# A change to a kernel

A Trainium2 kernel in raw Bass. Each change is traced through the code before it is run; then its result is given, and at the end why.

## The inputs

From the reference program:

~~~python
D_MODEL = 1024
BATCH = 1
SEQ = 256
DEPTH = 1
LRU_WIDTH = 512
LRU_BLOCKS = 8
LRU_BLOCK_DIM = LRU_WIDTH // LRU_BLOCKS
LRU_C = 8.0
CONV_WIDTH = 4
GDN_HEADS = 4
GDN_DK = 128
GDN_DV = 128
GDN_CHUNK = 64
SB_HEADS = 8
SB_DH = 64
SB_BLOCK = 128
GLA_HEADS = 4
GLA_DK = 128
GLA_DV = 128
GLA_GATE_RANK = 16
GLA_TAU = 16.0
GLA_CHUNK = 16
N_BRANCHES = 4
BRANCH_WIDTH = 512
N_EXPERTS = 16
N_GROUPS = 4
EXPERTS_PER_GROUP = N_EXPERTS // N_GROUPS
TOP_K = 2
D_EXPERT = 512
LN_EPS = 1e-5
NORM_EPS = 1e-6
DN_ALPHA = (2 * DEPTH) ** 0.25
DN_BETA = (8 * DEPTH) ** -0.25
IN_SPLITS = (
    LRU_WIDTH,
    3 * GDN_HEADS * GDN_DK,
    GDN_HEADS,
    GDN_HEADS,
    GDN_HEADS * GDN_DV,
    3 * SB_HEADS * SB_DH,
    GLA_HEADS * (2 * GLA_DK + GLA_DV),
    GLA_GATE_RANK,
    GLA_HEADS * GLA_DV,
    N_BRANCHES * D_MODEL,
)
D_IN = sum(IN_SPLITS)
_first_inputs = first_inputs
_narrow_inputs = first_inputs
DEPTH_2 = 2
N_MIXERS = 2
N_LAYERS_A = (DEPTH_2 + 1) // 2
def setup_inputs(seed=0):
    out = dict(first_inputs(seed))
    for name, value in second_inputs(seed + 1).items():
        if name != "x":
            out[name + "_2"] = value
    return out
def setup_inputs(seed=0):
    import zlib
    import numpy as np
    out = dict(_drawn_inputs(seed))
    spreads = {}
    factors = {'ada_b_2': 6.74,
     'pre_norm_2': 7.525,
     'post_norm_2': 8.0,
     'diff_lambda_2': 8.0,
     'diff_subln_2': 8.0}
    for name, (base, spread) in spreads.items():
        noise = np.random.default_rng([zlib.crc32(name.encode()), seed]).standard_normal(out[name].shape)
        drawn = base * np.exp(spread * noise) if base else spread * noise
        out[name] = __import__('jax').numpy.asarray(drawn.astype(out[name].dtype))
    for name, factor in factors.items():
        out[name] = (out[name] * factor).astype(out[name].dtype)
    return out
~~~

## The kernel

This version passes the check below. Parts that the changes do not touch are left out, as marked.

~~~python
import math
from collections import Counter
from contextlib import ExitStack
import numpy as np
import concourse.bass as bass
from concourse import mybir
F32 = mybir.dt.float32
I32 = mybir.dt.int32
F32R = mybir.dt.float32r
ALU = mybir.AluOpType
ACT = mybir.ActivationFunctionType
AX = mybir.AxisListType
S = 256
D = 1024
DT = D // 128
LRU, BRANCH, HEADS = 512, 512, 4
EXPERTS, D_EXPERT = 16, 512
GROUPS, IN_GROUP = 4, 4
# ... lines 19 to 22 left out
A_IN, DIFF_IN = 1736, 3072
# ... lines 24 to 28 left out
R = 6
UNIT = 2048
# ... lines 31 to 47 left out
BRANCH_ORDER = [0, 2, 3, 1]
PROJ_UNITS = {"a": 2, "b": 8, "c": 6, "d": 8}
STEPS = [("proj", w, u) for w in "abcd" for u in range(PROJ_UNITS[w])]
def _put(after, steps):
    k = STEPS.index(after) + 1
    STEPS[k:k] = steps
PROJ = list(STEPS)
WHOLE = 2
# ... lines 56 to 60 left out
_put(PROJ[6], [("b_conv", 1), ("b_conv", 2)])
_put(PROJ[7], [("b_conv", 3), ("b_conv", 4)])
_put(PROJ[8], [("b_conv", 5), ("b_conv", 6), ("b_silu", 0)])
_put(PROJ[9], [("b_conv", 7), ("a_gates",)])
_put(PROJ[10], [("b_conv", 8), ("b_silu", 1)])
_put(PROJ[11], [("a_mult", 0)])
_put(PROJ[12], [("a_mult", 1)])
_put(PROJ[13], [("b_conv", 9), ("b_conv", 10)])
_put(PROJ[14], [("a_scan",)])
_put(PROJ[15], [("b_conv", 11)])
_put(PROJ[16], [("b_silu", 2)])
_put(PROJ[18], [("b_norm",)])
for p in range(WHOLE, len(PROJ)):
    _put(("cols",) if p == 3 else PROJ[p - 2], [("split", p)])
for n in reversed(range(EARLY_ADA)):
    _put([s for s in STEPS if s[0] == "proj"][2 + n * 16 // EARLY_ADA], [("ada", n)])
def _weave(steps, tiles):
    out, put = [], 0
    for n, s in enumerate(steps):
# ... lines 80 to 84 left out
_MERGE = [("merge", k) for k in range(4 * DT)]
_put(("split", 23), [("c_z", 0)])
STEPS.append(_MERGE[0])
for hp in range(4):
    if hp < 3:
        STEPS.append(("c_z", hp + 1))
    STEPS += [("c_cum", hp)] + _MERGE[2 * hp + 1:min(2 * hp + 3, 8)] + [("c_out", hp)]
STEPS += [("d_gate",), ("b_pre",)] + [("ada", n, 1) for n in range(NEXT_ADA)]
STEPS += [_MERGE[8], _MERGE[9], ("d_attn",), _MERGE[10], ("d_intra",)]
STEPS += _weave([("d_chunk", c) for c in range(16)], _MERGE[11:14])
STEPS += [("d_end",), _MERGE[14], _MERGE[15], ("b_rows",), ("b_decay",), _MERGE[16], _MERGE[17], ("b_kk",), _MERGE[18],
          ("b_nat",), _MERGE[19]]
# ... lines 97 to 103 stand in the diff
        return w[k % 8 * 128:k % 8 * 128 + 128, k // 8 * 2048:k // 8 * 2048 + 2048].rearrange("(t p) n -> p t n", p=128), 1, 2048
    return w[(k - 32) * 256:(k - 32) * 256 + 256, 8192:9216].rearrange("(t p) n -> p t n", p=128), 2, 1024
def expert_units():
    out = []
    for s in range(RUNS + 1):
# ... lines 109 to 113 left out
def weight_loads(A):
    out = []
    def cols(w, c0, n):
# ... lines 117 to 123 left out
        out.append((w[r0:r0 + n, :].rearrange("(t p) n -> p t n", p=p), m, w.shape[1], p))
    def square(w):
        for r in range(0, D, 256):
            rows(w, r, 256)
    w_in, w_branch = A["w_in"][0], A["w_branch"][0]
# ... lines 129 to 135 stand in the diff
    for step, *which in STEPS:
        if step == "proj":
# ... lines 138 to 154 stand in the diff
            if half:
                mix = "dsa" if layer == 0 else "diff"
                marks["attention", layer] = len(out)
                cols(A[mix + "_w_in_2"][0], 0, A_IN if layer == 0 else DIFF_IN)
                if layer == 0:
                    for n in range(NEXT_ADA, ADA_UNITS):
                        ada(1, n)
                square(A[mix + "_w_out_2"][0])
            marks[layer, half] = len(out)
            g, u, d = (A["ffn_w_%s_2" % k][layer][half] for k in ("gate", "up", "down"))
            for c in range(0, D_FF, 256):
                c = min(c, D_FF - 256)
                cols(g, c, 256)
                cols(u, c, 256)
                rows(d, c, 256)
    return out, marks
class Line:
    def __init__(self, eng, sem, own):
        self.eng, self.sem, self.own = eng, sem, own
# ... lines 174 to 179 left out
    def tell(self, ins, name, n=1):
        self.sent[name] += n
        ins.then_inc(self.sem(name), n)
    def see(self, name, k=1):
        self.seen[name] += k
        self.eng.wait_ge(self.sem(name), self.seen[name])
# ... lines 186 to 188 left out
def build(nc, A, out):
    ctx = ExitStack()
    sems = {}
    def sem(name):
        if name not in sems:
            sems[name] = ctx.enter_context(nc.semaphore("s_" + name))
        return sems[name]
    def buf(name, *shape, dt=F32, ctx=ctx):
        return ctx.enter_context(nc.sbuf_tensor(name, list(shape), dt))
    loads, marks = weight_loads(A)
    moe = marks["moe"]
    split_no = {}
    expert_at = {u: moe + k for k, u in enumerate(expert_units())}
# ... lines 202 to 208 stand in the diff
        split_no[first + 3], split_no[first + 4], split_no[first + 2] = k + 2, k + 3, k + 4
    lo_at = {n: 2 * (k + 1) for n, k in split_no.items()}
    def lo_wait(eng, n, r=0, back=0):
        eng.wait_ge(sem("w_lo"), r * 12 + (lo_at[n] - back))
    def is_wide(n):
        return any(a <= n < a + k and (n - a) % 3 < 2 for a, k in split_runs)
# ... lines 215 to 219 left out
    def quad_ends(layer, k):
        return sum(len(QUAD_UNITS[QUADS[l][j]]) for l, j in DRAINS[:DRAINS.index((layer, k)) + 1])
    with ctx:
        merged = buf("merged", 128, DT, S)
        m0 = ExitStack()
        w_lo = buf("w_lo", 128, R, UNIT, dt=F32R, ctx=m0)
        m0.close()
        ring = buf("ring", 128, R, UNIT)
        m0 = ExitStack()
        xm_hi = buf("xm_hi", 128, DT, S, dt=F32R, ctx=m0)
        buf("xT_place", 128, DT, S, ctx=m0)
        wm_hi = buf("wm_hi", 128, 2, UNIT, dt=F32R, ctx=m0)
        m0.close()
        xs = buf("xs", 128, 2, D)
        m0 = ExitStack()
        rows_lo = buf("rows_lo", 128, 2, DT, 128, dt=F32R, ctx=m0)
        rows_hi = buf("rows_hi", 128, 2, DT, 128, dt=F32R, ctx=m0)
        m0.close()
        xT = buf("xT", 128, DT, S)
        rowbc = buf("rowbc", 128, 4, D)
# ... lines 240 to 243 left out
        wr = buf("wr", 128, DT, 16)
        router_bias = buf("router_bias", 128, 16)
        ada_row = buf("ada_row", 128, 512)
        cols = buf("cols", 128, 128)
# ... lines 248 to 252 left out
        P = ctx.enter_context(nc.psum_tensor("P", [128, 8, 512], F32))
        m0 = ExitStack()
# ... lines 255 to 261 left out
        parity = buf("parity", 128, 2, ctx=m0)
        small = buf("small", 128, 128, ctx=m0)
        wsm = buf("wsm", 128, DT, 24, ctx=m0)
        lrT = buf("lrT", 16, S, ctx=m0)
        wup = buf("wup", 16, 512, ctx=m0)
# ... lines 267 to 272 stand in the diff
        m1 = ExitStack()
        sb_q = buf("sb_q", 128, 4, S, ctx=m1)
        sb_k = buf("sb_k", 128, 4, S, ctx=m1)
        sb_v = buf("sb_v", 128, 2, 512, ctx=m1)
        gl_q = buf("gl_q", 128, 4, S, ctx=m1)
        gl_k = buf("gl_k", 128, 4, S, ctx=m1)
        m2 = ExitStack()
        wsm_parts = buf("wsm_parts", 128, 2, DT, 40, dt=F32R, ctx=m2)
        m2.close()
        gl_v = buf("gl_v", 128, 2, 512, ctx=m1)
        m2 = ExitStack()
# ... lines 284 to 289 left out
        xm_lo = buf("xm_lo", 128, DT, S, dt=F32R, ctx=m2)
        a_i, a_t, nsq = yT[1], yT[3], merged
        m2.close()
        m2 = ExitStack()
        c_zs = buf("c_zs", 128, 2, 2, 384, ctx=m2)
        c_e = buf("c_e", 128, 2, 2, 384, ctx=m2)
        c_sp = buf("c_sp", 128, 2, 2, 384, ctx=m2)
        c_w = buf("c_w", 128, 2, 2, 384, ctx=m2)
        m2.close()
        m2 = ExitStack()
# ... lines 300 to 326 stand in the diff
        m0 = ExitStack()
        hid = buf("hid", 128, 2, S, ctx=m0)
        hid_hi = buf("hid_hi", 128, 4, S, dt=F32R, ctx=m0)
        hid_lo = buf("hid_lo", 128, 4, S, dt=F32R, ctx=m0)
        x_parts = buf("x_parts", 128, 2, DT, S, dt=F32R, ctx=m0)
# ... lines 332 to 335 left out
        m1 = ExitStack()
        w_hi = buf("w_hi", 128, R, UNIT, dt=F32R, ctx=m1)
        rt = buf("rt", 128, 16, 32, ctx=m1)
        sc = buf("sc", 128, 32, ctx=m1)
        comb = buf("comb", 128, 32, ctx=m1)
        iota_i = buf("iota_i", 128, SLOTS, dt=I32, ctx=m1)
        slot_no = buf("slot_no", 128, SLOTS, ctx=m1)
        own_no = buf("own_no", 128, TILES, ctx=m1)
        srt = buf("srt", 128, 64, ctx=m1)
        tile_group = buf("tile_group", 128, 8, dt=I32, ctx=m1)
        to_slot = buf("to_slot", 128, 2, SLOTS, dt=F32R, ctx=m1)
        to_token = buf("to_token", 128, TILES, S, dt=F32R, ctx=m1)
        slot_diag = buf("slot_diag", 128, 2, 128, ctx=m1)
        own_w = buf("own_w", 128, 2, IN_GROUP, ctx=m1)
        run_w = buf("run_w", 128, RUNS, ctx=m1)
        y_hi = buf("y_hi", 128, D, dt=F32R, ctx=m1)
        y_lo = buf("y_lo", 128, D, dt=F32R, ctx=m1)
        m1.close()
        m1 = ExitStack()
        m2 = ExitStack()
# ... lines 356 to 364 left out
        m2 = ExitStack()
        buf("w_hi_again", 128, R, UNIT, ctx=m2)
        proj = buf("proj", 128, 2, DIFF_IN, ctx=m2)
# ... lines 368 to 400 left out
        def _(sp):
            for i in range(2):
                sp.dma_start(xs[:, i, :], A["x"][0][i * 128:i * 128 + 128, :]).then_inc(sem("x_rest" if i else "x_here"), 16)
# ... lines 404 to 418 left out
            for n, load in enumerate(loads):
                if n >= R:
                    sp.wait_ge(sem(after_unit[n - R][0]), after_unit[n - R][1])
# ... lines 422 to 424 left out
                if moe <= n < moe + len(expert_at):
                    sp.dma_start(ring[:, n % R, :], expert_source(*load)).then_inc(sem("unit%d" % (n % R)), 16)
                    continue
                src, m, k, p = load
                sp.dma_start(ring[0:p, n % R, 0:m * k].rearrange("p (m k) -> p m k", k=k), src)\
                  .then_inc(sem("unit%d" % (n % R)), 16)
            for i in range(2):
                sp.wait_ge(sem("x_final"), i + 1)
                sp.dma_start(out[0][i * 128:i * 128 + 128, :], xs[:, i, :]).then_inc(sem("stored"), 16)
            sp.wait_ge(sem("stored"), 32)
        @block.gpsimd
        def _(pool):
# ... lines 437 to 440 left out
            def load(dst, src, name, **kw):
                pool.dma_start(dst, src, **kw).then_inc(sem(name), 16)
# ... lines 443 to 507 left out
            def store_quad(layer, k):
                rows, p = raw_rows(layer, QUADS[layer][k])
                pool.wait_ge(sem("ada_out"), DRAINS.index((layer, k)) + 1)
                pool.dma_start(rows, ada_row[0:p:32, :]).then_inc(sem("ada_stored"), 16)
            def load_modr(layer):
                pool.wait_ge(sem("ada_stored"), 16 * (1 + DRAINS.index((layer, ADA_QUADS - 1))))
                load(modr[:, layer, :], mod_raw[layer].rearrange("(p q) -> p q", q=128), "modr_here")
            def store_mod(layer):
                g.see("modr")
                pool.dma_start(mod[layer].rearrange("(p q) -> p q", q=128), modr[:, layer, :]).then_inc(sem("mod_stored"), 16)
                pool.wait_ge(sem("mod_stored"), 16 * (layer + 1))
# ... lines 519 to 529 stand in the diff
            g.done(pool.iota(iota_i[:, 0:TILES], [[128, TILES]], 0, channel_multiplier=1))
            g.done(pool.tensor_copy(own_no[:, :], iota_i[:, 0:TILES]))
            g.mark("masks")
            for k in range(EARLY, ADA_QUADS):
                store_quad(0, k)
            load_modr(0)
            load(adab[:, :, :], A["ada_b_2"].rearrange("l (p q) -> p l q", q=128), "modr_here")
            store_mod(0)
            def mod_row(layer, k):
                return mod[layer][k * D:k * D + D]
            def load_pre(n):
# ... lines 541 to 545 left out
                load(pre_scale, mod_row(layer, 3 * sub + 1).partition_broadcast(128), "pre_here")
                load(pre_rows[:, 1, :], A["pre_norm_2"][layer][sub].partition_broadcast(128), "pre_here")
                g.see("pre_scaled")
                load(pre_shift, mod_row(layer, 3 * sub).partition_broadcast(1), "shift_here")
            load_pre(0)
            for n in range(6):
                layer, sub = n // 3, n % 3
                g.see("post_free")
                load(rowbc[:, 0, :], A["post_norm_2"][layer][sub].partition_broadcast(128), "post_here")
                load(rowbc[:, 1, :], mod_row(layer, 3 * sub + 2).partition_broadcast(128), "post_here")
# ... lines 556 to 564 left out
        def _(pe):
            t = Line(pe, sem, "pe")
            unit = [0]
            def take(ahead=0):
                n = unit[0]
                unit[0] += 1
                pe.wait_ge(sem("unit%d" % (n % R)), 16 * (n // R + 1))
                return ring[:, n % R, :]
            def mm(o, l, r, start=True, stop=True, **kw):
                return pe.matmul(o, l, r, start=start, stop=stop, **kw)
            def mm3(o, l, r, start, stop):
                mm(o, l[0], r[0], start, False)
                mm(o, l[0], r[1], False, False)
                return mm(o, l[1], r[0], False, stop)
            def turn_tile(i, ready=None, src=xs, bank=2):
                if ready:
                    t.see(ready)
                for b in range(2):
                    for k in range(4):
                        o = P[:, bank + 2 * b + i, k * 128:k * 128 + 128]
                        x = pe.transpose(o, src[:, i, (4 * b + k) * 128:(4 * b + k + 1) * 128], ident[:, :])
                    t.tell(x, "xt_psum%d" % b)
            def turn_normed(n, i):
# ... lines 588 to 596 left out
                t.see("turnable")
                for b in range(2):
                    for k in range(4):
                        c = (4 * b + k) * 128
                        x = mm(P[:, turn_bank(n) + 2 * i + b, k * 128:k * 128 + 128], h[:, i, c:c + 128], ident[:, :], start=False,
                               skip_group_check=True)
                    t.tell(x, "xt_psum%d" % b)
# ... lines 604 to 625 stand in the diff
                for k in range(2):
                    x = part(2, last[0], k, 1)
                t.tell(x, "unit_used")
                part(3, last[1], 0, 1)
                turn_first()
                t.tell(part(3, last[1], 1, 1), name)
            def proj_bank():
                k = t.sent["proj"]
                if k >= 2:
                    pe.wait_ge(sem("proj_out"), k - 1)
                return k % 2
            def whole_unit():
                w = take().rearrange("p (m n) -> p m n", n=256)
                for c in range(2):
                    bank = proj_bank()
                    for d in range(DT):
                        x = mm(P[:, bank, 0:S], w[:, d, c * 128:c * 128 + 128], xT[:, d, :], start=d == 0, stop=d == DT - 1)
                    t.tell(x, "proj")
            def split_unit(p, rows):
                n = unit[0]
                unit[0] += 1
                lo_wait(pe, n)
                w = [part.rearrange("p (m n) -> p m n", n=256) for part in (wm_hi[:, p % 2, :], w_lo[:, n % R, :])]
                for k in range(2):
                    bank, r = proj_bank(), slice(k * 128, k * 128 + 128)
                    for d in range(DT):
                        if rows:
                            x = mm3(P[:, bank, 0:256], (xm_hi[:, d, r], xm_lo[:, d, r]), [part[:, d, :] for part in w],
                                    start=d == 0, stop=d == DT - 1)
                        else:
                            x = mm3(P[:, bank, 0:S], [part[:, d, r] for part in w], (xm_hi[:, d, :], xm_lo[:, d, :]),
                                    start=d == 0, stop=d == DT - 1)
                    t.tell(x, "proj")
# ... lines 659 to 695 left out
            def p_c_z(hp):
                if hp == 0:
                    t.see("a_done")
                    pe.wait_ge(sem("b_rs"), 1)
                    pe.wait_ge(sem("proj_out"), 2 * sum(PROJ_UNITS[w] for w in "abc"))
# ... lines 701 to 729 left out
            def p_d_attn():
                t.see("d_q")
                pe.wait_ge(sem("y2"), 4)
                pe.wait_ge(sem("ada_out"), DRAINS.index((1, 0)) + 1)
# ... lines 734 to 810 left out
            def p_b_xy(lv, half):
# ... lines 812 to 814 left out
                for u in range(4 * half, 4 * half + 4):
                    o = slice((u % 4) * 128, (u % 4) * 128 + 128)
# ... lines 817 to 820 left out
            def p_b_uw():
                t.see("b_dve")
                for u in range(8):
                    o = slice((u % 4) * 128, (u % 4) * 128 + 128)
                    mm(P[:, 2 + u // 4, o], b_XT[:, u, :], b_vb[:, u, :])
                    x = mm(P[:, 4 + u // 4, o], b_kbg[:, u, :], b_XT[:, u, :])
                t.tell(x, "b_uw")
# ... lines 828 to 836 left out
            def p_b_o(c):
                i, b = c // 2, 64 * (c % 2)
                r = slice(b, b + 64)
# ... lines 840 to 844 left out
                for hh in range(4):
                    u = 4 * i + hh
                    o = P[:, 6 + hh // 2, (hh % 2) * S + c * 64:(hh % 2) * S + c * 64 + 64]
                    if c:
                        mm(o, b_S[:, (c - 1) % 2, hh, :], b_qd[:, u, r], stop=False)
                    x = mm(o, b_vn[r, hh, :], b_at[r, u, r], start=not c)
                t.tell(x, "b_o")
# ... lines 852 to 869 stand in the diff
                for c in range(4):
                    x = mm(P[:, k % 2, S:2 * S], held["w"][:, c, (d % 4) * 128:(d % 4) * 128 + 128], yT[n][:, c, :],
                           start=c == 0, stop=c == 3)
                t.tell(x, "branch_psum")
            def p_ada(n, layer=0):
                unit_no = ADA_ORDER[layer][n]
                q = min(unit_no // 8, 4)
                k = QUADS[layer].index(q)
                d = unit_no % 8 if q < 4 else 2 * (unit_no - 32)
                w = take().rearrange("p (m n) -> p m n", n=2048 if q < 4 else 1024)
                if n == 0 and layer == 0:
                    t.see("cond")
                if d == 0:
                    earlier = [m for m, (l, j) in enumerate(DRAINS[:DRAINS.index((layer, k))]) if BANKS[l][j] == BANKS[layer][k]]
                    if earlier:
                        pe.wait_ge(sem("ada_out"), earlier[-1] + 1)
                for dd in range(w.shape[1]):
                    for j in range(w.shape[2] // 512):
                        x = mm(P[32 * j:32 * j + 1, BANKS[layer][k], :], cols[:, V_C + d + dd:V_C + d + dd + 1],
# ... lines 889 to 891 left out
            def fill_ada(count):
                for _ in range(count):
                    p_ada(late_ada[0])
                    late_ada[0] += 1
            pe_steps = {"cols": p_cols, "small": p_small, "beta": p_beta, "proj": p_proj, "a_gates": p_a_gates, "b_norm": p_b_norm,
                        "c_z": p_c_z, "c_cum": p_c_cum, "c_out": p_c_out, "d_gate": p_d_gate, "d_attn": p_d_attn,
                        "d_intra": p_d_intra, "d_chunk": p_d_chunk, "d_end": p_d_end, "b_rows": p_b_rows,
                        "b_kk": p_b_kk, "b_nat": p_b_nat, "b_y": p_b_y, "b_xy": p_b_xy, "b_uw": p_b_uw, "b_w": p_b_w,
                        "b_o": p_b_o, "b_end": p_b_end, "merge": p_merge, "ada": p_ada}
            def first_mixer():
                for i in range(2):
                    pe.wait_ge(sem("x_rest" if i else "x_here"), 16)
                    turn_tile(i, bank=4)
                x_taken()
# ... lines 906 to 914 stand in the diff
                for d in range(DT):
                    if arriving and d % 4 == 0:
                        t.see("x_hi" if d else "x_hi0")
                    mm(o, x_hi[:, d, r], w[0][:, d, :], start=d == 0, stop=False)
                    mm(o, x_hi[:, d, r], w[1][:, d, :], start=False, stop=False)
                for d in range(DT):
                    if arriving and d % 4 == 0:
                        t.see("x_lo")
                    x = mm(o, x_lo[:, d, r], w[0][:, d, :], start=False, stop=d == DT - 1)
                return x
            def gate_up(f, w, gate, up, col, read):
                if read is not None:
                    pe.wait_ge(sem("hid"), read)
                for k, src in enumerate((gate, up)):
                    for d in range(DT):
                        x = mm3(P[0:w, f % 2, k * S:k * S + S], [part[:, d, col:col + w] for part in src],
                                (x_hi[:, d, :], x_lo[:, d, :]), start=d == 0, stop=d == DT - 1)
                return x
            def down(f, w, wd, row, ready, start, stop, tiles=(0, 1)):
                pe.wait_ge(sem("hid"), ready)
                for i in tiles:
                    for c in range(2):
                        x = mm3(P[:, 4 + 2 * i + c, :], [part[0:w, f, i * 128:i * 128 + 128] for part in (hid_hi, hid_lo)],
                                [part[0:w, row, c * 512:c * 512 + 512] for part in wd], start=start, stop=stop)
                return x
            def unit_at(n0, j, r, wide=256):
                lo_wait(pe, n0 + j, r)
                return [w[:, (n0 + j) % R, 0:(DT * wide if wide != D else UNIT)].rearrange("p (m n) -> p m n", n=wide)
                        for w in (w_hi, w_lo)]
            def first_tiles(n, n0, h0):
                wide = unit_at(n0, 0, 0), unit_at(n0, 1, 0)
# ... lines 946 to 954 left out
                wide = unit_at(n0, 3, 0), unit_at(n0, 4, 0)
                pe.wait_ge(sem("hid_rows"), rows + 1)
                gate_up(2, 128, wide[0], wide[1], 0, None).then_inc(sem("gu"), 1)
# ... lines 958 to 962 left out
                gate_up(3, 128, wide[0], wide[1], 128, None).then_inc(sem("gu"), 1)
# ... lines 964 to 967 left out
            def four_tiles(n0, r, h0):
                wide = [None, None]
                for f in range(4):
                    c = f // 2
                    if f % 2 == 0:
                        wide = unit_at(n0, 3 * c, r), unit_at(n0, 3 * c + 1, r)
                    gate_up(f, 128, wide[0], wide[1], (f % 2) * 128, r * 4 + (h0 + f - 1)).then_inc(sem("gu"), 1)
# ... lines 975 to 1014 left out
            def expert_unit(name, s, half):
                n = expert_at[name, s, half]
                lo_wait(pe, n)
# ... lines 1018 to 1035 left out
            def down_half(s, half):
                w = expert_unit("w_down", s, half)
                r = slice(s % 2 * 128, s % 2 * 128 + 128)
                first, last = s % IN_GROUP == 0, s % IN_GROUP == IN_GROUP - 1
# ... lines 1040 to 1050 left out
            def experts():
                turn_tile(1, "turnable")
# ... lines 1053 to 1059 left out
                for s in range(RUNS + 1):
# ... lines 1061 to 1067 left out
                    if s < RUNS:
# ... lines 1069 to 1072 left out
                        else:
                            pe.wait_ge(sem("ada_out"), DRAINS.index((0, EARLY + s)) + 1)
# ... lines 1075 to 1114 left out
            def ffn(n):
# ... lines 1116 to 1120 left out
                wide = unit_at(m, 0, 0), unit_at(m, 1, 0)
                gate_up(0, 128, wide[0], wide[1], 0, k0 - 1).then_inc(sem("gu"), 1)
                gate_up(1, 128, wide[0], wide[1], 128, k0).then_inc(sem("gu"), 1)
                held, last = unit_at(m - R, 5, 0, D), unit_at(m, 2, 0, D)
# ... lines 1125 to 1132 left out
            def turns(pieces):
                for k in range(0, len(pieces), 4):
# ... lines 1135 to 1137 left out
                    part = pieces[k:k + 4]
# ... lines 1139 to 1141 left out
            def project(sub, widths):
                for n, (u, i) in enumerate(project_order(len(widths))):
                    w, width = unit_at(unit[0] + u, 0, 0), widths[u]
                    k = t.sent["proj"]
                    pe.wait_ge(sem("proj_out"), k - 1)
                    t.tell(one_tile(P[:, k % 2, 0:width], i, [p[:, :, 256 - width:256] for p in w], arriving=u == 0), "proj")
# ... lines 1148 to 1223 left out
            def differential(sub):
# ... lines 1225 to 1231 left out
                def scores(n):
# ... lines 1233 to 1236 left out
                    else:
                        pe.wait_ge(sem("proj_out"), t.sent["proj"])
# ... lines 1239 to 1275 left out
                def ahead(u):
# ... lines 1277 to 1288 left out
        def _(act):
            a = Line(act, sem, "act")
            def f(o, i, fn, name=None, **kw):
                a.done(act.activation(o, i, fn, **kw), name)
# ... lines 1293 to 1295 left out
            def take_xT(sub=None):
                a.see("xt_psum1", 2)
                bank = 4 if sub else 6
# ... lines 1299 to 1309 left out
            def high(n0, js, r=0):
                for j in js:
                    if n0 + j in split_no:
                        slot, half = (n0 + j) % R, UNIT // 2
                        act.wait_ge(sem("unit%d" % slot), r * 16 + 16 * ((n0 + j) // R + 1))
                        for c in (0, half):
                            act.activation(w_hi[:, slot, c:c + half], ring[:, slot, c:c + half],
                                           ACT.Copy).then_inc(sem("w_hi"), 1)
# ... lines 1318 to 1325 left out
            def a_angles():
                a.see("sp_in")
                f(rope[:, :, :, :], rope[:, :, :, :], ACT.Sin)
            def a_cols():
# ... lines 1330 to 1360 left out
            def high_proj(p):
                n = marks["proj"][p]
                act.wait_ge(sem("unit%d" % (n % R)), 16 * (n // R + 1))
                for c in (0, UNIT // 2):
                    act.activation(wm_hi[:, p % 2, c:c + UNIT // 2], ring[:, n % R, c:c + UNIT // 2], ACT.Copy).then_inc(sem("w_hi"), 1)
# ... lines 1366 to 1391 left out
            def a_a_mult(half):
# ... lines 1393 to 1397 left out
            def a_a_scan():
# ... lines 1399 to 1445 left out
            def a_b_nat():
                a.see("b_nat")
                f(b_X[:, :, :], P[:, 6:8, :], ACT.Copy, "branch_act")
            def a_b_y(lv, half):
                a.see("b_Yp")
                f(b_Y[:, 4 * half:4 * half + 4, :], P[:, 2 + half, :].rearrange("p (h s) -> p h s", s=128), ACT.Copy, "b_Y")
            def a_b_uw():
                a.see("b_uw")
                f(b_u[:, :, :], P[:, 2:4, :], ACT.Copy)
                f(b_wT[:, :, :], P[:, 4:6, :], ACT.Copy, "branch_act")
            def a_b_end():
                a.see("b_o", 4)
                f(b_sq[:, :, :], P[:, 6:8, :], ACT.Square, "squares")
                a.see("square_sums")
                rsqrt(b_sq[:, :, :], P[:, 2:4, :], 1 / 128, eps_ln[:, 1:2], "branch_act")
            def a_merge(k):
                if k >= 2:
# ... lines 1463 to 1469 stand in the diff
                         "b_end": a_b_end, "merge": a_merge, "ada": a_ada}
            def table(fn):
                f(st[:, 63:64], eps_ln[:, 0:1], fn)
            def layer_norm_rs(eps=0):
# ... lines 1474 to 1488 left out
            tiles, unit = [0], [moe]
            def high_at(n):
                act.wait_ge(sem("unit%d" % (n % R)), 16 * (n // R + 1))
                for c in (0, UNIT // 2):
                    act.activation(w_hi[:, n % R, c:c + UNIT // 2], ring[:, n % R, c:c + UNIT // 2], ACT.Copy).then_inc(sem("w_hi"), 1)
            def sorted_rows(k, q, bank):
                a.see("x_sorted")
                r = slice(k % 2 * 128, k % 2 * 128 + 128)
                f(x_parts[:, :, 2 * q:2 * q + 2, r], P[:, bank, :].rearrange("p (h c s) -> p h c s", h=2, s=128), ACT.Copy, "x_taken")
            def y_high(k):
# ... lines 1499 to 1501 left out
                for c in range(2):
                    f(y_hi[:, c * 512:c * 512 + 512], P[:, 5 + c, :], ACT.Copy, "run_hi")
# ... lines 1504 to 1668 left out
            def a_differential(n):
# ... lines 1670 to 1675 left out
                def head_roots(hg, fn):
                    o = sq_o[:, hg * 512:hg * 512 + 512]
                    if fn == ACT.Ln:
                        a.see("square_sums")
                        bank = (0, 1, 2 + (a.sent["pt_out"] + 1) % 2, 4)[hg]
# ... lines 1681 to 1717 left out
        def _(dve):
            v = Line(dve, sem, "dve")
            def tt(o, x, y, op, name=None):
                v.done(dve.tensor_tensor(o, x, y, op), name)
# ... lines 1722 to 1734 left out
            def take_xT(sub=None):
                v.see("xt_psum0", 2)
                bank = 2 if sub else 4
# ... lines 1738 to 1753 left out
            def low(n0, js, r=0):
                for j in js:
                    n = n0 + j
                    if n in split_no:
                        slot, half = n % R, UNIT // 2
                        for q, c in enumerate((0, half)):
                            dve.wait_ge(sem("w_hi"), r * 12 + (2 * split_no[n] + q + 1))
                            dve.tensor_tensor(w_lo[:, slot, c:c + half], ring[:, slot, c:c + half],
                                              w_hi[:, slot, c:c + half].bitcast(F32), ALU.subtract).then_inc(sem("w_lo"), 1)
            def rope_angles():
# ... lines 1764 to 1787 left out
            def v_cols():
# ... lines 1789 to 1791 left out
                hi, lo = (wsm_parts[:, h, :, 0:32].rearrange("p d (e n) -> p d e n", e=2) for h in range(2))
# ... lines 1793 to 1824 left out
            def low_proj(p):
                n = marks["proj"][p]
                for q, c in enumerate((0, UNIT // 2)):
                    dve.wait_ge(sem("w_hi"), 2 * split_no[n] + q + 1)
                    dve.tensor_tensor(w_lo[:, n % R, c:c + UNIT // 2], ring[:, n % R, c:c + UNIT // 2],
                                      wm_hi[:, p % 2, c:c + UNIT // 2].bitcast(F32), ALU.subtract).then_inc(sem("w_lo"), 1)
            def v_a_conv(half):
                dve.wait_ge(sem("proj_out"), 4)
# ... lines 1833 to 1841 left out
            def v_a_mult(half):
# ... lines 1843 to 1848 left out
            def v_a_scan():
# ... lines 1850 to 1857 left out
            def v_b_conv(c):
                dve.wait_ge(sem("proj_out"), 5 + c)
# ... lines 1860 to 1978 left out
            def v_b_w(c):
                i, b = c // 2, 64 * (c % 2)
                r = slice(b, b + 64)
# ... lines 1982 to 1985 left out
                tt(b_vn[r, :, :], b_u[r, 4 * i:4 * i + 4, :], P[r, 2, :].rearrange("p (h s) -> p h s", s=128), ALU.subtract, "b_dve")
            def v_b_o(c):
# ... lines 1988 to 1996 left out
                if c < 2:
                    if c:
                        dve.wait_ge(sem("b_o"), c + 1)
                    tt(b_S[:, (c + 1) % 2, :, :], new, along(small[:, 92 + 4 * c:96 + 4 * c], 128), ALU.mult)
            def v_b_end():
                v.see("branch_act")
                branch_end(b_sq[:, :, :].rearrange("p a b -> p (a b)"), 6, V_NB, gate_b, yT[1], "y1")
                v.mark("b_read")
            def v_merge(k):
                d = k % DT
                v.see("sg")
                if d % 4 == 3:
                    v.mark("unit_used", 3)
                p = P[:, k % 2, S:2 * S]
                if k < DT:
                    stt(merged[:, d, :], sg[:, k % 2, :], 1.0, p, ALU.add, ALU.mult, "merged")
# ... lines 2013 to 2019 stand in the diff
                         "b_kk": v_b_kk, "b_nat": v_b_nat, "b_y": v_b_y, "b_xy": v_b_xy, "b_uw": v_b_uw,
                         "b_w": v_b_w, "b_o": v_b_o, "b_end": v_b_end, "merge": v_merge}
            def layer_affine(i, g, b, name=None):
                tt(xs[:, i, :], xs[:, i, :], rowbc[:, g, :], ALU.mult)
                tt(xs[:, i, :], xs[:, i, :], rowbc[:, b, :], ALU.add, name)
# ... lines 2025 to 2029 left out
            def row_scale(i, src, name=None):
                v.see("row_rs")
                recip(st[:, 4 + i:5 + i], st[:, 4 + i:5 + i])
                ts(xs[:, i, :], src[:, i, :], st[:, 2 * i:2 * i + 1], st[:, 4 + i:5 + i], ALU.subtract, ALU.mult, name)
            def route():
# ... lines 2035 to 2065 left out
                held, slot = srt[:, 16:24].rearrange("p (i g) -> p i g", i=2), srt[:, 24:26]
# ... lines 2067 to 2094 left out
            def hidden(k, r, h0, done=0):
# ... lines 2096 to 2098 left out
                x, hi = hid[done:128, k % 2, :], hid_hi[done:128, k, :]
# ... lines 2100 to 2102 left out
                dve.tensor_copy(hi, x).then_inc(sem("hid_part"), 1)
                dve.wait_ge(sem("hid_part"), r * 8 + (n + 2))
                dve.tensor_tensor(hid_lo[done:128, k, :], x, hi.bitcast(F32), ALU.subtract).then_inc(sem("hid"), 1)
# ... lines 2106 to 2108 left out
            def low_at(n):
                for q, c in enumerate((0, UNIT // 2)):
                    dve.wait_ge(sem("w_hi"), 2 * split_no[n] + q + 1)
                    dve.tensor_tensor(w_lo[:, n % R, c:c + UNIT // 2], ring[:, n % R, c:c + UNIT // 2],
                                      w_hi[:, n % R, c:c + UNIT // 2].bitcast(F32), ALU.subtract).then_inc(sem("w_lo"), 1)
# ... lines 2114 to 2122 left out
            tiles, unit = [0], [moe]
# ... lines 2124 to 2212 left out
            def out_rows(n, i):
                v.see("out")
                tt(h[:, i, 512:D], P[:, out_bank(n) + 1 + 2 * i, :], rowbc[:, 1, 512:D], ALU.mult, "row")
                v.see("row_rs")
                tt(h[:, i, 0:512], P[:, out_bank(n) + 2 * i, :], rowbc[:, 1, 0:512], ALU.mult)
                if i and n < 5:
                    v.mark("post_free")
# ... lines 2220 to 2241 left out
            def v_ffn(n):
# ... lines 2243 to 2249 left out
                dve.tensor_tensor(hid_lo[:, 0:2, :].rearrange("p a b -> p (a b)"), P[:, 2, :],
                                  hid_hi[:, 0:2, :].rearrange("p a b -> p (a b)").bitcast(F32), ALU.subtract).then_inc(sem("hid"), 2)
# ... lines 2252 to 2291 left out
            def v_sparse(sub):
                low(unit[0], range(2, len(SPARSE_WIDTHS)))
                dve.wait_ge(sem("proj_out"), proj_before[0] + 10)
# ... lines 2295 to 2297 left out
                dve.wait_ge(sem("proj_out"), proj_before[0] + 14)
# ... lines 2299 to 2357 left out
            def v_differential(sub):
                low(unit[0], range(2, DIFF_IN // 256 - 1))
                dve.wait_ge(sem("proj_out"), proj_before[0] + 16)
# ... lines 2361 to 2373 left out
                dve.wait_ge(sem("proj_out"), proj_before[0] + 24)
# ... lines 2375 to 2407 left out
            for i in range(2):
# ... lines 2409 to 2411 left out
                else:
                    dve.wait_ge(sem("ln_here"), 80)
# ... lines 2414 to 2416 left out
            dve.wait_ge(sem("ln_here"), 80)
# ... lines 2418 to 2435 left out
~~~

## The check

Each version is built for the chip and then run in the instruction-level simulator with its race detector on. The run must end, and the outputs must be finite and agree with the reference within bounds. A version can fail by a data race, a semaphore race, a deadlock, NaN or inf, wrong values, a read of memory that it has not written, or a refusal by the build. The simulator fills memory that was never written with NaN and refuses most reads of bytes that still belong to an earlier tile.

## Change 1, to the kernel above

~~~diff
--- before.py
+++ after.py
@@ -97,7 +97,14 @@
 STEPS += _weave([(s, lv, half) for lv in range(1, 6) for s in ("b_y", "b_xy") for half in range(2)]
                 + [("b_uw",)] + [(s, c) for c in range(4) for s in ("b_w", "b_o")] + [("b_end",)],
                 _MERGE[20:22])
-STEPS += _MERGE[22:25] + [("angles",)] + _MERGE[25:30] + [("sines",)] + _MERGE[30:32]
+_put(("b_uw",), [("tail_hi", 0), ("tail_hi", 1), ("tail_hi", 2)])
+_put(("b_o", 3), [("tail_lo", 0), ("tail_lo", 1)])
+STEPS += [("y_parts",), _MERGE[22], ("tail_lo", 2), _MERGE[23], _MERGE[24], ("tail_hi", 3), ("angles",), ("tail_lo", 3), _MERGE[25], ("tail_hi", 4),
+          ("out_parts", 0), ("tail_lo", 4), _MERGE[26], ("out_parts", 1), _MERGE[27], ("tail_hi", 5), ("out_parts", 2), ("tail_lo", 5), _MERGE[28],
+          ("tail_hi", 6), ("out_parts", 3), ("tail_lo", 6), _MERGE[29], ("tail_hi", 7), ("out_parts", 4), ("tail_lo", 7), ("sines",),
+          _MERGE[30], ("out_parts", 5), _MERGE[31], ("out_parts", 6), ("out_parts", 7), ("tail_hi", 8), ("tail_hi", 9), ("tail_lo", 8), ("tail_lo", 9)]
+TAIL = 24
+TAIL_PLACE = 3, 1, 2, 0, 1, 2, 3, 1, 2, 0
 def ada_source(A, layer, k):
     w = A["ada_w_2"][layer]
     if k < 32:
@@ -129,7 +136,7 @@
     for c, n in ((C_A, 512), (C_GDN, 1536), (C_GATE_B, 512), (C_SB, 1536), (C_GLA, 1536), (C_GATE_D, 512)):
         cols(w_in, c, n)
     projections, out = out, []
-    ada_at, proj_at = set(), []
+    ada_at, proj_at, tail_at = set(), [], []
     def ada(layer, n):
         ada_at.add(len(out))
         out.append((*ada_source(A, layer, ADA_ORDER[layer][n]), 128))
@@ -138,17 +145,20 @@
             proj_at.append(len(out))
             out.append(projections.pop(0))
         elif step == "merge":
-            b, d = BRANCH_ORDER[which[0] // DT], which[0] % DT
+            b, d, first = BRANCH_ORDER[which[0] // DT], which[0] % DT, len(out)
             if d % 4 == 0:
                 out.append((w_branch[b][:, d * 128:d * 128 + 512].rearrange("(t p) n -> p t n", p=128), 4, 512, 128))
             if d % 2 == 0:
                 cols(w_in, C_MERGE + b * D + d * 128, 256)
+            if which[0] >= TAIL:
+                tail_at += range(first, len(out))
         elif step == "ada":
             ada(which[1] if len(which) > 1 else 0, which[0])
+    tail_at += range(len(out), len(out) + 4)
     square(A["w_out"][0])
     for n in range(EARLY_ADA, ADA_UNITS):
         ada(0, n)
-    marks = {"moe": len(out), "ada": ada_at, "proj": proj_at}
+    marks = {"moe": len(out), "ada": ada_at, "proj": proj_at, "tail": tail_at}
     out += expert_units()
     for layer in range(2):
         for half in range(2):
@@ -202,7 +212,7 @@
     split_runs = [(marks[l, h], 3 * FF_GROUPS) for l in range(2) for h in range(2)]
     attention_runs = [(marks["attention", 0], -(-A_IN // 256)), (marks["attention", 1], DIFF_IN // 256)]
     for n in range(len(loads)):
-        if n in marks["proj"][WHOLE:] or any(a <= n < a + k for a, k in [(moe, len(expert_at))] + split_runs + attention_runs):
+        if n in marks["proj"][WHOLE:] or n in marks["tail"] or any(a <= n < a + k for a, k in [(moe, len(expert_at))] + split_runs + attention_runs):
             split_no[n] = len(split_no)
     for first in (split_runs[0][0], split_runs[2][0]):
         k = split_no[first]
@@ -267,6 +277,9 @@
         yT = [buf(f"yT{b}", 128, 4, S, ctx=m0) for b in range(4)]
         sg = buf("sg", 128, 2, S, ctx=m0)
         tmpm = buf("tmpm", 128, S, ctx=m0)
+        m1 = ExitStack()
+        out_lo = buf("out_lo", 128, DT, S, dt=F32R, ctx=m1)
+        m1.close()
         qkv = buf("qkv", 128, 12, S, ctx=m0)
         gate_b = buf("gate_b", 128, 4, S, ctx=m0)
         gate_d = buf("gate_d", 128, 4, S, ctx=m0)
@@ -300,27 +313,36 @@
         d_B = buf("d_B", 128, 4 * S, ctx=m2)
         d_y = buf("d_y", 128, 4 * S, ctx=m2)
         d_e = buf("d_e", 128, 4 * S, ctx=m2)
-        d_reset = buf("d_reset", 128, 4 * S, ctx=m2)
+        m3 = ExitStack()
+        d_reset = buf("d_reset", 128, 4 * S, ctx=m3)
+        m3.close()
+        d_at = buf("d_at", 128, 8, 128, ctx=m2)
         d_gl = buf("d_gl", 128, 4, 16, ctx=m2)
         d_kd = buf("d_kd", 128, 4, S, ctx=m2)
-        d_at = buf("d_at", 128, 8, 128, ctx=m2)
         d_kn = buf("d_kn", 128, 2, 8, 128, ctx=m2)
         d_S = d_B[:, :].rearrange("p (a b) -> p a b", b=512)
         m2.close()
         m1.close()
         m1 = ExitStack()
         b_r1, b_r2 = (rowbc[:, k, :].rearrange("p (a b) -> p a b", b=128) for k in range(2))
+        m2 = ExitStack()
+        tail_parts = buf("tail_parts", 128, 3, UNIT, dt=F32R, ctx=m2)
+        y_parts = buf("y_parts", 128, 2, 4, S, dt=F32R, ctx=m2)
+        out_hi = buf("out_hi", 128, DT, S, dt=F32R, ctx=m2)
+        m2.close()
         b_dm = buf("b_dm", 128, 8, 128, ctx=m1)
         b_eg = buf("b_eg", 128, 8, 128, ctx=m1)
         b_N = buf("b_N", 128, 8, 128, ctx=m1)
-        b_at = buf("b_at", 128, 8, 128, ctx=m1)
-        b_X = buf("b_X", 128, 8, 128, ctx=m1)
         b_XT = buf("b_XT", 128, 8, 128, ctx=m1)
         b_kbg = buf("b_kbg", 128, 8, 128, ctx=m1)
+        b_vb = buf("b_vb", 128, 8, 128, ctx=m1)
+        b_at = buf("b_at", 128, 8, 128, ctx=m1)
         b_kd = buf("b_kd", 128, 8, 128, ctx=m1)
-        b_vb = buf("b_vb", 128, 8, 128, ctx=m1)
+        b_X = buf("b_X", 128, 8, 128, ctx=m1)
         b_vn = buf("b_vn", 128, 4, 128, ctx=m1)
         b_S = buf("b_S", 128, 2, 4, 128, ctx=m1)
+        tail_last = buf("tail_last", 128, UNIT, dt=F32R, ctx=m1)
+        tail_hi = [tail_parts[:, 0, :], tail_parts[:, 1, :], tail_parts[:, 2, :], tail_last[:, :]]
         b_Nl, b_Y, b_u, b_wT, b_qd, b_sq = b_r1, b_r2, b_r1, b_dm, b_eg, b_X
         m1.close()
         m0.close()
@@ -519,11 +541,11 @@
             for k in range(EARLY):
                 store_quad(0, k)
             store_quad(1, 0)
-            pool.wait_ge(sem("proj_out"), 2 * len(PROJ))
-            load(xs[:, :, :], A["x"][0].rearrange("(i p) d -> p i d", p=128), "ln_here")
             pool.wait_ge(sem("b_read"), 1)
             for k, name in enumerate(("ln1_g", "ln1_b", "ln2_g", "ln2_b")):
                 load(rowbc[:, k, :], A[name][0].partition_broadcast(128), "ln_here")
+            pool.wait_ge(sem("merged"), 4 * DT)
+            load(xs[:, :, :], A["x"][0].rearrange("(i p) d -> p i d", p=128), "ln_here")
             pool.wait_ge(sem("mixed"), 1)
             g.done(pool.iota(iota_i[:, :], [[1, SLOTS]], 0, channel_multiplier=0))
             g.done(pool.tensor_copy(slot_no[:, :], iota_i[:, :]))
@@ -604,22 +626,29 @@
             def x_taken():
                 t.see("xt_dve")
                 t.see("xt_act")
-            def square_out(lhs, name, turn_first, bank=4, ahead=lambda u: None):
+            def square_out(lhs, name, turn_first, bank=4, ahead=lambda u: None, parts=None):
                 def part(u, w, k, i):
                     for c in range(2):
-                        x = mm(P[:, bank + 2 * i + c, :], lhs(2 * u + k, i), w[:, k, c * 512:c * 512 + 512],
-                               start=(u + k == 0), stop=(2 * u + k == 7))
+                        o, q = P[:, bank + 2 * i + c, :], slice(c * 512, c * 512 + 512)
+                        if parts:
+                            x = mm3(o, lhs(2 * u + k, i), [p[:, k, q] for p in w], start=(u + k == 0), stop=(2 * u + k == 7))
+                        else:
+                            x = mm(o, lhs(2 * u + k, i), w[:, k, q], start=(u + k == 0), stop=(2 * u + k == 7))
                     return x
+                def whole(u):
+                    return take().rearrange("p (m n) -> p m n", n=D)
+                unit_of = parts or whole
                 for u in range(2):
                     ahead(u)
-                    w = take().rearrange("p (m n) -> p m n", n=D)
+                    w = unit_of(u)
                     for k in range(2):
                         for i in range(2):
                             x = part(u, w, k, i)
                     t.tell(x, "unit_used")
-                last = [take().rearrange("p (m n) -> p m n", n=D) for _ in range(2)]
+                last = [unit_of(u) for u in (2, 3)] if parts is None else [None, None]
                 for u in (2, 3):
                     ahead(u)
+                    last[u - 2] = last[u - 2] or unit_of(u)
                     for k in range(2):
                         x = part(u, last[u - 2], k, 0)
                 t.tell(x, name)
@@ -852,18 +881,41 @@
             def p_b_end():
                 norm_sum(2, b_sq[:, :, :].rearrange("p a b -> p (a b)"))
             held = {}
+            def tail_unit():
+                n = unit[0]
+                unit[0] += 1
+                return n
+            def tail_weights(n, wide):
+                lo_wait(pe, n)
+                j = marks["tail"].index(n)
+                return [w.rearrange("p (m n) -> p m n", n=wide) for w in (tail_hi[TAIL_PLACE[j]], w_lo[:, n % R, :])]
+            def split_merge(bank, d, g, w):
+                g = tail_weights(g, 256)
+                for c in range(DT):
+                    mm3(P[:, bank, 0:S], [part[:, c, (d % 2) * 128:(d % 2) * 128 + 128] for part in g], (xm_hi[:, c, :], xm_lo[:, c, :]),
+                        start=c == 0, stop=c == DT - 1)
+                w = tail_weights(w, 512)
+                if d == 0:
+                    t.see("xm")
+                for c in range(4):
+                    x = mm3(P[:, bank, S:2 * S], [part[:, c, (d % 4) * 128:(d % 4) * 128 + 128] for part in w],
+                            [y_parts[:, h, c, :] for h in range(2)], start=c == 0, stop=c == 3)
+                t.tell(x, "branch_psum")
             def p_merge(k):
                 n, d = BRANCH_ORDER[k // DT], k % DT
-                if d == 0:
+                if d == 0 and k < TAIL:
                     pe.wait_ge(sem("y%d" % n), 4 if n == 2 else 1)
                 if k < 2:
                     pe.wait_ge(sem("proj_out"), t.sent["proj"] - 1 + k)
                 if d % 4 == 0:
-                    held["w"] = take().rearrange("p (m n) -> p m n", n=512)
+                    held["w"] = tail_unit() if k >= TAIL else take().rearrange("p (m n) -> p m n", n=512)
                 if d % 2 == 0:
-                    held["g"] = take().rearrange("p (m n) -> p m n", n=256)
+                    held["g"] = tail_unit() if k >= TAIL else take().rearrange("p (m n) -> p m n", n=256)
                 if k >= 2:
                     pe.wait_ge(sem("merged"), k - 1)
+                if k >= TAIL:
+                    split_merge(k % 2, d, held["g"], held["w"])
+                    return
                 for c in range(DT):
                     mm(P[:, k % 2, 0:S], held["g"][:, c, (d % 2) * 128:(d % 2) * 128 + 128], xT[:, c, :],
                            start=c == 0, stop=c == DT - 1)
@@ -906,9 +958,9 @@
                 for step, *which in STEPS:
                     if step in pe_steps:
                         pe_steps[step](*which)
-                pe.wait_ge(sem("merged"), 4 * DT)
                 t.see("b_read")
-                square_out(lambda k, i: merged[:, k, i * 128:i * 128 + 128], "mixer_out", lambda: turn_tile(0, "turnable"))
+                square_out(lambda k, i: [part[:, k, i * 128:i * 128 + 128] for part in (out_hi, out_lo)], "mixer_out",
+                           lambda: turn_tile(0, "turnable"), ahead=lambda u: t.see("xm", 2), parts=lambda u: tail_weights(tail_unit(), D))
                 fill_ada(9)
             def one_tile(o, i, w, arriving=False):
                 r = slice(i * 128, i * 128 + 128)
@@ -1463,7 +1515,18 @@
                     act.wait_ge(sem("merged"), k - 1)
                 a.see("branch_psum")
                 f(sg[:, k % 2, :], P[:, k % 2, 0:S], ACT.Tanh, "sg", scale=0.5)
-            act_steps = {"a_mult": a_a_mult, "a_scan": a_a_scan, "sines": a_angles, "cols": a_cols,
+            def a_tail_hi(j):
+                n, hi = marks["tail"][j], tail_hi[TAIL_PLACE[j]]
+                act.wait_ge(sem("unit%d" % (n % R)), 16 * (n // R + 1))
+                for c in (0, UNIT // 2):
+                    act.activation(hi[:, c:c + UNIT // 2], ring[:, n % R, c:c + UNIT // 2], ACT.Copy).then_inc(sem("w_hi"), 1)
+            def a_y_parts():
+                act.wait_ge(sem("y1"), 1)
+                f(y_parts[:, 0, :, :], yT[1][:, :, :], ACT.Copy, "xm_hi")
+            def a_out_parts(d):
+                act.wait_ge(sem("merged"), TAIL + d + 1)
+                f(out_hi[:, d, :], merged[:, d, :], ACT.Copy, "xm_hi")
+            act_steps = {"tail_hi": a_tail_hi, "y_parts": a_y_parts, "out_parts": a_out_parts, "a_mult": a_a_mult, "a_scan": a_a_scan, "sines": a_angles, "cols": a_cols,
                          "small": a_small, "beta": a_beta, "split": high_proj, "proj": a_proj, "a_gates": a_a_gates, "b_silu": a_b_silu,
                          "b_norm": a_b_norm, "c_z": a_c_z, "c_cum": a_c_cum, "c_out": a_c_out, "d_gate": a_d_gate,
                          "d_end": a_d_end, "b_decay": a_b_decay, "b_nat": a_b_nat, "b_y": a_b_y, "b_uw": a_b_uw,
@@ -2013,7 +2076,19 @@
                 else:
                     stt(tmpm[:, :], sg[:, k % 2, :], 1.0, p, ALU.add, ALU.mult)
                     tt(merged[:, d, :], merged[:, d, :], tmpm[:, :], ALU.add, "merged")
-            dve_steps = {"a_mult": v_a_mult, "a_scan": v_a_scan, "angles": rope_angles, "cols": v_cols,
+            def v_tail_lo(j):
+                n, hi = marks["tail"][j], tail_hi[TAIL_PLACE[j]]
+                for q, c in enumerate((0, UNIT // 2)):
+                    dve.wait_ge(sem("w_hi"), 2 * split_no[n] + q + 1)
+                    dve.tensor_tensor(w_lo[:, n % R, c:c + UNIT // 2], ring[:, n % R, c:c + UNIT // 2],
+                                      hi[:, c:c + UNIT // 2].bitcast(F32), ALU.subtract).then_inc(sem("w_lo"), 1)
+            def v_y_parts():
+                v.see("xm_hi")
+                tt(y_parts[:, 1, :, :], yT[1][:, :, :], y_parts[:, 0, :, :].bitcast(F32), ALU.subtract, "xm")
+            def v_out_parts(d):
+                v.see("xm_hi")
+                tt(out_lo[:, d, :], merged[:, d, :], out_hi[:, d, :].bitcast(F32), ALU.subtract, "xm")
+            dve_steps = {"tail_lo": v_tail_lo, "y_parts": v_y_parts, "out_parts": v_out_parts, "a_mult": v_a_mult, "a_scan": v_a_scan, "angles": rope_angles, "cols": v_cols,
                          "beta": v_small, "split": low_proj, "a_conv": v_a_conv, "a_gates": v_a_gates, "b_conv": v_b_conv,
                          "b_norm": v_b_norm, "b_pre": v_b_pre, "c_z": v_c_z, "c_cum": v_c_cum, "d_gate": v_d_gate, "d_attn": v_d_attn,
                          "d_chunk": v_d_chunk, "d_end": v_d_end, "b_decay": v_b_decay,
~~~

### Trace

1. Hunks in order.
- STEPS: adds `tail_hi`, `tail_lo`, `y_parts` and `out_parts` steps around merges 22..31.
- `weight_loads`: records `marks["tail"]`.
- `split_no`: includes the tail units.
- Buffers: `out_lo` over `qkv`; `d_at` over `d_reset`; `tail_parts`, `y_parts` and `out_hi` over reordered `b_*` buffers; `tail_last` is new.
- Pool: the `xs` load moves after `merged` 32.
- `square_out`: gains `parts`; the order of taking units changes.
- PE merges 24..31: become `mm3`, banks 0/1.
- `first_mixer`: drops `pe.wait_ge(sem("merged"), 4 * DT)`.
- ACT and DVE: new steps that signal `w_hi`, `w_lo`, `xm_hi` and `xm`.

2. Units. Merge 24 adds a branch unit and a cols unit, 26 cols, 28 branch and cols, 30 cols: j0..j5. `square(A["w_out"][0])` gives j6..j9. That is ten entries, and `TAIL_PLACE` has ten. No ada or proj step lies between, so the units are consecutive. `tail_hi` and `tail_lo` each appear in order 0..9, so the `w_hi` and `w_lo` counts match `split_no`.

3. Overlay bytes. Six 4096-byte buffers, `b_dm` to `b_vb`, make 24576, equal to `tail_parts`. `y_parts` (8192) covers `b_at` and `b_kd`; `out_hi` (8192) covers `b_X`, `b_vn` and half of `b_S`; `tail_last` sits at 43008..51200. Does `tail_hi` 1 destroy `b_N`/`b_XT`, or 2 destroy `b_kbg`/`b_vb`, too early? Both follow `a.see("b_uw")`, told by PE's last matmul reading `b_XT`, `b_vb` and `b_kbg`. `tail_hi` 3 overwrites `b_dm`/`b_eg` after `a_merge(24)`, hence after `b_end`. `a_y_parts` waits `y1`, after `a.see("b_o", 4)`. These close.

4. Place reuse. j4 takes place 1 from j1 after ACT has seen `branch_psum` for merge 25, the last reader of j1. j5 replaces j2 after merge 27, j6 replaces j0 after 28, j7 replaces j4 after 29, and j8 and j9 replace j5 and j3 after 31. Each is covered by `a.see("branch_psum")`.

5. `xm_hi` and `xm_lo` are now read until merge 31. `xm_hi` shares bytes with `xs`; the pool load now waits for `merged` 32, which follows those matmuls. `xm_lo` starts after left-out lines 284 to 289, so its byte offset cannot be formed. The `d_reset`/`d_at` overlay shortens the d region by 4096, to 24576 + 28928 = 53504, and `tail_last` ends at 51200. Whether `xm_lo` starts above 53504 is not printed. The readers of `d_reset` are also left out.

6. Could the chain stall? `y_parts` on DVE sees `xm_hi` from ACT, which waits `y1` from an earlier DVE step. Out part 0 on ACT needs `merged` 25, after `v_merge(24)`; DVE runs merge 25 before its own out part 0, while ACT has already issued merge 25. j3..j5 load after `v_merge(23)`, j6..j8 after `v_merge(27)`, j9 after `v_merge(31)`. `tail_hi` 9 comes after merge 31 on ACT. No cycle appears.

7. Operands. `tail_parts`, `y_parts`, `out_hi`, `out_lo` and `tail_last` are F32R and written by ACT or DVE into SBUF. Halves match: 8 x 256, 4 x 512, 2 x 1024. The two groups in banks 0/1 run one after the other, so a second `first_mm` clears only the bits of a finished group; the Trainium skill's PSUM page says the data stay.

8. `xm` counts: y part 1, then eight out parts. PE sees 1 at merge 24, then 2 before each of u = 0..3, total 9. Each pair covers k = 2u and 2u+1, so every `out_hi`/`out_lo` row is written before it is read.

9. The removed wait on `merged` 32. It held PE until `v_merge(31)` was through. What else depended on it? DVE raises `unit_used` in `v.mark("unit_used", 3)` at d % 4 == 3, and PE in `t.tell(x, "unit_used")` after each of u = 0 and 1. Let C be the count after `v_merge(27)`. Formerly `v_merge(31)` made C+3 and PE then made C+4 and C+5.

10. Is PE's u = 0 increment still ordered after DVE's mark? After the matmuls of merge 31, PE needs `b_read` (old), `xm` for out parts 0 and 1 (on DVE before merge 28) and `w_lo` for j6 (before merge 29). For u = 1 it needs out parts 2 and 3 (before 30) and `tail_lo` 7 (before 30). On `merged`, `p_merge(31)` itself waits only for 30. None is `v_merge(31)`, which must first see `sg` from ACT's Tanh. So PE's two increments and DVE's 3 are unordered: the count may go C+1, C+2, C+5 or C+3, C+4, C+5.

11. Who waits in that range? SP before j9 and the loads after it: `sp.wait_ge(sem(after_unit[n - R][0]), after_unit[n - R][1])`, for units j3, j4 and j5. The table itself is left out. If the threshold is C+3 for all three, two PE increments cannot reach it alone; PE stops before u = 3, which needs j9. If it counts one per unit, C+1 can be met by PE alone. In both cases which increments bring the count there depends on the schedule, since increments of two engines on one counter lost the edge that ordered them. The skill's architecture page says that engines run in parallel and synchronize only through semaphores, so nothing else supplies the order.

12. Data. PE finished reading j3..j5 before its own increments, and DVE finished its tail subtractions earlier, so an early load would probably not damage values. The fault is in the semaphore, not in bytes.

13. Weighing. Overlays, place reuse, counts and order of steps close. The unseen items are the start of `xm_lo` and the `d_reset` readers. The unordered `unit_used` increments of PE and DVE, left by the removed wait, are the strongest fault, and a race detector that requires waits to have a determined set of increments should report it. The forecast is a semaphore race, with some doubt because the threshold may still force DVE's increment.

Verdict before the run: it fails with a semaphore race (chance of passing: 40 in 100).

### Result

The version failed with a semaphore race.

~~~text
SemaphoreRace: PE (I-3861) increments semaphore 108:s_unit_used from 48 to 49 and is not ordered after SP (I-199)'s wait for it >= 46, which can be met by DVE (I-14194) (incremented it to 48) and also by this update: on hardware the wait may pass after either.
~~~

## Trying a fix

Steps 9 to 11 found this fault. DVE's mark in `v_merge(31)` makes `s_unit_used` 48, PE's u = 0 `t.tell` makes 49, and SP's wait for 46 can count either. The dropped wait on `merged` 32 has to order PE after DVE's mark.

~~~diff
--- before.py
+++ after.py
@@ -960,4 +960,5 @@
                         pe_steps[step](*which)
                 t.see("b_read")
+                pe.wait_ge(sem("merged"), 4 * DT)
                 square_out(lambda k, i: [part[:, k, i * 128:i * 128 + 128] for part in (out_hi, out_lo)], "mixer_out",
                            lambda: turn_tile(0, "turnable"), ahead=lambda u: t.see("xm", 2), parts=lambda u: tail_weights(tail_unit(), D))
~~~

`v_merge(31)` marks `unit_used` before it signals `merged` 32, so both PE increments now follow the increments that SP's waits up to 48 count. No deadlock is added: that merge needs only matmuls issued before the wait. No count or space changes. The first race may have hidden another fault: the unprinted start of `xm_lo`, or a left-out DVE wait on `ln_here` that relied on `xs` being loaded first. These weigh moderately. Chance of passing: 77 in 100.

The patched version passed the check.

The run confirms that the restored wait cures the reported race and that no second fault shows in the check; the patched version was not run on a chip. It adds more order than needed: only the first `t.tell` must follow DVE's mark, so the overlap of the u = 0 matmuls with `v_merge(31)` is given up. "needs only matmuls" is false: `v_merge(31)` also sees `sg` from ACT. The `ln_here` risk guessed at left-out lines.

## Why change 1 failed

An increment that could also meet a `>=` wait must be ordered; after the wait, or after the increments that the wait counted, is enough. The message names such an increment, PE's, with neither order. The deleted wait gave the second order, since `v_merge(31)` marks before it signals `merged`. ACT and DVE were done with the slots of j3 and j4, and PE's reads precede its tell. By the printed code only the checker objects (not run on a chip).

The trace in hindsight. The trace's forecast was right. Steps 9 and 10 decided it: the removed wait and the list of what PE still waits for. Step 6 is false where it has j9 load after `v_merge(31)`: in the failing version the threshold likely guarding that load is 46, and PE's tell from 45 reaches it alone. Step 11 rested on a table left out; the message settles C = 45 and a threshold of 46, which fits one per unit. Its "In both cases" is too wide: at a threshold of C+3 only DVE's mark could bring the count there, since PE's third tell needs out parts 6 and 7, which DVE runs after `v_merge(31)`. Step 5 left the start of `xm_lo` and the readers of `d_reset` open; the patched version keeps those overlays, so the simulator found no fault there. No second fault was named.

To carry over. When a wait is removed because new waits cover its data, list the semaphores the waiting engine raises afterwards and check whether another engine raises the same one without an order between them. An increment that is ordered after each `>=` wait it could meet, or after the increments which that wait counted, is safe.
